# A change to a kernel

A Trainium2 kernel in raw Bass. Each change is traced through the code before it is run; then its result is given, and at the end why.

## The inputs

From the reference program:

~~~python
D_MODEL = 1024
BATCH = 1
SEQ = 512
DEPTH = 2
GRID_W = 64
CTX_LEN = 256
EPS = 1e-6
POOL_WINDOWS = (2, 4, 8, 16)
POOL_GROUPS = len(POOL_WINDOWS)
POOL_GROUP_DIM = D_MODEL // 8
POOL_WIDTH = POOL_GROUPS * POOL_GROUP_DIM
SGU_HEADS = 4
SGU_HEAD_DIM = D_MODEL // 8
SGU_WIDTH = SGU_HEADS * SGU_HEAD_DIM
CHUNK = 128
AB_IN = 2 * POOL_WIDTH + 3 * SGU_WIDTH
AB_MIX = POOL_WIDTH + SGU_WIDTH
FNET_HEADS = 4
FNET_HEAD_DIM = D_MODEL // 8
FNET_WIDTH = FNET_HEADS * FNET_HEAD_DIM
MLA_HEADS = 8
QK_NOPE = 64
QK_ROPE = 32
V_DIM = 64
Q_LORA = D_MODEL // 4
KV_LORA = D_MODEL // 8
MLA_WIDTH = MLA_HEADS * V_DIM
CD_IN = 2 * FNET_WIDTH + Q_LORA + KV_LORA + QK_ROPE + MLA_WIDTH
CD_MIX = FNET_WIDTH + MLA_WIDTH
ROPE_AXIS = QK_ROPE // 2
ROPE_BASE = 10000.0
Q_BLOCK = 128
ALPHA = (2 * DEPTH) ** 0.25
BETA = (8 * DEPTH) ** -0.25
N_EVEN = (DEPTH + 1) // 2
N_ODD = DEPTH // 2
CHUNK_2 = 64
HEAD_DIM = 64
N_HEADS_TOTAL = D_MODEL // HEAD_DIM
N_HEADS_B = N_HEADS_TOTAL // 4
def setup_inputs(seed=0):
    out = dict(first_inputs(seed))
    for name, value in second_inputs(seed + 1).items():
        if name != "x":
            out[name + "_2"] = value
    return out
def setup_inputs(seed=0):
    import zlib
    import numpy as np
    out = dict(_drawn_inputs(seed))
    spreads = {}
    factors = {'ctx': 8.0,
     'c_ctx': 5.279,
     'ab_b_mod': 8.0,
     'ab_pool_scale': 8.0,
     'ab_sgu_b': 8.0,
     'cd_b_mod': 8.0,
     'cd_q_norm': 8.0,
     'cd_kv_norm': 8.0,
     'cd_w_q_up': 6.632,
     'diff_lambda_k1_2': 8.0,
     'rel_bias_2': 2.681}
    for name, (base, spread) in spreads.items():
        noise = np.random.default_rng([zlib.crc32(name.encode()), seed]).standard_normal(out[name].shape)
        drawn = base * np.exp(spread * noise) if base else spread * noise
        out[name] = __import__('jax').numpy.asarray(drawn.astype(out[name].dtype))
    for name, factor in factors.items():
        out[name] = (out[name] * factor).astype(out[name].dtype)
    return out
~~~

## The kernel

This version passes the check below. Parts that the changes do not touch are left out, as marked.

~~~python
from contextlib import ExitStack
import math
import numpy as np
import concourse.bass as bass
from concourse import mybir
F32 = mybir.dt.float32
F32R = mybir.dt.float32r
ACT = mybir.ActivationFunctionType
ALU = mybir.AluOpType
AX = mybir.AxisListType
P = 128
D = 1024
KT = D // P
L = 512
# ... lines 15 to 18 left out
BANK = 512
# ... lines 20 to 46 left out
CD_PIECES = {n: divmod(i, 4) for i, n in enumerate((4, 6, 7, 8, 10, 12, 14, 15, 21, 22, 23, 24, 26, 27, 28, 30))}
LATE_MOD = [("ab_w_mod", c0) for c0 in range(2 * D, 3 * D, CW)] + [("cd_w_mod", c0) for c0 in range(0, 3 * D, CW)]
TAIL = 4
STARTS = {0: 0, 1: 512, 3: 896, 2: 1024}
# ... lines 51 to 56 left out
AB_STEPS.append(("end", 7))
MOD_BEHIND = {(1, 0, 0): (16,), (1, 0, 1): (17,), (1, 1, 0): (18, 19), (2, 0, 0): (20,), (2, 1, 0): (21,), (3, 0, 0): (22,), (3, 1, 0): (23,)}
for _i, _ch in enumerate((1, 2, 3, 4, 5, 8, 9)):
    if _ch < 9:
        AB_STEPS.append(("split", (2, 3, 4, 5, 8, 9)[_i]))
    for _j in range(2):
        for _r in range(2):
            AB_STEPS.append(("group", _ch, _j, _r))
            AB_STEPS += [("mod", n) for n in MOD_BEHIND.get((_ch, _j, _r), ())]
            if _ch in (4, 5) and _r == 0:
                AB_STEPS.append(("gate", _ch - 4, _j))
    AB_STEPS.append(("end", _ch))
AB_MID = [(kind, g, r) for kind in ("pool", "sgu") for r in range(2) for g in range(4)]
AB_TAIL = [("norm", "ab_x", 0), ("norm", "ab_x", 1), ("turn", "ab_x", 0), ("norm", "ab_x", 2), ("turn", "ab_x", 1), ("norm", "ab_x", 3),
           ("turn", "ab_x", 2), ("turn", "ab_x", 3), ("norm", "ab_c", 0), ("norm", "ab_c", 1)]
class Signal:
    def __init__(self, sem, step=1):
        self.sem, self.step, self.count, self.values = sem, step, 0, {}
    def mark(self, event):
        self.count += self.step
        self.values[event] = self.count
        return self.sem, self.step
    def __getitem__(self, event):
        return self.sem, self.values.get(event, 1)
    def top(self):
        return self.sem, max(1, self.count, *self.values.values(), 1)
class Tally:
    def __getattr__(self, name):
        return self
    def __call__(self, *args, **kwargs):
        return self
class Ring:
    def __init__(self, slots):
        self.slots, self.at = list(slots), 0
    def take(self):
        self.at += 1
        return self.slots[(self.at - 1) % len(self.slots)]
    def take_pair(self):
        if self.at % 2:
            self.take()
        b = self.take()
        self.take()
        return b
def weight_plan():
    plan, number = [], {}
    def add(key, *what):
        number[key] = len(plan)
        plan.append(what)
    for ch in (6, 0, 7, 1, 2, 3, 4, 5, 8, 9):
        add(("ab_in", ch), "ab_w_in", 0, "cols", ch * CW, CW, True)
    for c in range(4):
        add(("ab_out", c), "ab_w_out", 0, "rows", 256 * c, 2, True)
    for ch, (c0, n) in enumerate(CD_CHUNKS):
        add(("cd_in", ch), "cd_w_in", 0, "cols", c0, n, True)
    for c in range(2):
        add(("fnet", c), "cd_fnet_w", 0, "fnet", 256 * c, 256, True)
    for c in range(4):
        add(("cd", c), "cd_w_out", 0, "rows", 256 * c, 2, True)
    for layer in range(DEPTH):
        for f in (1, 2):
            if f == 2:
                for c, (_, pieces) in enumerate(MIX_CHUNKS):
                    add(("mix_in", layer, c), "w_in_2", layer, "pieces", pieces, CW, True)
                for c in range(4):
                    add((("mix", layer), c), "w_out_2", layer, "rows", 256 * c, 2, True)
            for c in range(FF // CW):
                add(("gate", f, layer, c), f"ffn{f}_w_gate_2", layer, "cols", c * CW, CW, True)
                add(("up", f, layer, c), f"ffn{f}_w_up_2", layer, "cols", c * CW, CW, True)
            for c in (*range(FT // 2 - 3), FT // 2 - 2, FT // 2 - 1, FT // 2 - 3):
                add((("ffn", f, layer), c), f"ffn{f}_w_down_2", layer, "rows", 256 * c, 2, True)
    return plan, number
def mix_streams():
    bands = [(h, t) for p in (0, 1) for t in range(NT) for h in (2 * p, 2 * p + 1)] + [(h, t) for t in range(NT) for h in (4, 5)]
    diffs = [(h, t) for p in (0, 1) for t in range(NT) for h in (2 * p, 2 * p + 1)]
    streams = {}
    for letter, name, items in (("a", "band_scores", bands), ("b", "band_turn", bands), ("c", "band_values", bands), ("d", "diff_scores", diffs),
                                ("e", "diff_weights", diffs), ("f", "diff_turn", diffs), ("g", "diff_values", diffs)):
        streams[letter] = [(name, i, *item) for i, item in enumerate(items)]
# ... lines 135 to 141 stand in the diff
    for c in range(2, len(MIX_CHUNKS)):
        dense.append(("chunk", c))
        if MIX_CHUNKS[c][0][0] == "V":
            dense += [("project_v", c, t, piece) for t in range(NT) for piece in range(2)]
            streams["k"] += [("keep_v", c, t) for t in range(NT)]
        else:
            dense += [("project", c, part, piece) for part in range(2) for piece in range(4)]
            streams["k"] += [("keep", c, part) for part in range(2)]
    streams["p"] = dense + [("projected",)] + [("out", t, c, h) for t in range(NT) for c in range(TAIL) for h in range(2)]
    streams["w"] = [("split", c + 1) for c in range(2, len(MIX_CHUNKS))] + [("split_out", 1), ("split_out", 2), ("split_out", 3), ("split_next",)]
    streams["x"] = [("stick_split", i) for i in range(3)]
    for letter, name, n in (("m", "assemble_norm", NT), ("l", "assemble_gain", NT), ("y", "out_end", NT), ("q", "square", NT - 1), ("r", "turn", NT - 1)):
        streams[letter] = [(name, t) for t in range(n)]
    streams["n"], streams["o"] = ([("assemble_turn", t, part) for t in range(NT)] for part in range(2))
    streams["v"] = [("widen",)]
    return streams
MIX_ENGINES = {"chunk": "pe", "project": "pe", "project_v": "pe", "keep": "act", "keep_v": "act", "projected": "pe", "out": "pe", "out_end": "act dve pool", "widen": "pe",
# ... lines 159 to 171 stand in the diff
            "xmxxlcccowwncmaalomymlnlcqcooynqrywqryr"),
    "pool": "stststmmymmqyqyqy",}
def mix_order(engine):
    at = {letter: iter([step for step in steps if engine in MIX_ENGINES[step[0]].split()]) for letter, steps in mix_streams().items()}
    order = [next(at[letter]) for letter in MIX_LETTERS[engine]]
    assert all(next(rest, None) is None for rest in at.values())
    return order
PLAN, CHUNK = weight_plan()
MIX_ORDER = {engine: mix_order(engine) for engine in MIX_LETTERS}
LATE_BAND = 20
BAND_ITEM = {(step[2], step[3]): step[1] for step in MIX_ORDER["dve"] if step[0] == "band_scores"}
DIFF_ITEM = {(step[2], step[3]): step[1] for step in MIX_ORDER["pe"] if step[0] == "diff_scores"}
def build(nc, A, out):
    ctx = ExitStack()
    names = [0]
    def sb(scope, name, shape, dt=F32):
        names[0] += 1
        return scope.enter_context(nc.sbuf_tensor(f"{name}_{names[0]}", shape, dt))
    with ctx:
        signals = []
        def signal(name, step=1):
            signals.append(Signal(ctx.enter_context(nc.semaphore(name)), step))
            return signals[-1]
        vecs_landed, ident_landed = signal("vectors_landed", 16), signal("ident_landed", 16)
        x_landed, ctx_landed = [signal(f"x_landed_{i}", 16) for i in range(NT)], signal("ctx_landed", 16)
        raw_landed = [signal(f"raw_landed_{i}", 16) for i in range(2)]
        mod_landed = [signal(f"mod_w_landed_{i}", 16) for i in range(8)]
        late_landed = [signal(f"late_mod_landed_{i}", 16) for i in range(3)]
        pool_w_landed, sgu_w_landed, sgu_b_landed = (signal(f"{n}_landed", 16) for n in ("pool_w", "sgu_w", "sgu_b"))
        pre_g_landed = signal("pre_g_landed", 16)
        count_landed, post_g_landed = signal("inv_count_landed", 16), signal("post_g_landed", 16)
        g_row_landed, b_row_landed = signal("g_row_landed", 16), signal("b_row_landed", 16)
        dft_d_landed, dft_l_landed, mla_landed = (signal(f"{n}_landed", 16) for n in ("dft_d", "dft_l", "mla"))
        band_landed, stick_landed = signal("band_bias_landed", 16), signal("stick_consts_landed", 16)
        lam_landed, dist_landed = signal("lambda_consts_landed", 16), signal("distances_landed", 16)
        stored = signal("stored", 16)
        psum_full = signal("psum_full")
        w_hi_made, silu_c_made, mod_row_made = signal("w_hi_made"), signal("silu_c_made"), signal("mod_row_made")
        scaled_act, h_hi_made, ab_kept = signal("scaled_by_act"), signal("h_hi_made"), signal("ab_kept")
        gb_silu, gate_row_made, normed = signal("gb_silu_made"), signal("gate_row_made"), signal("normed")
        cd_kept, squared, f_cs_made = signal("cd_kept"), signal("squared"), signal("f_cs_made")
        f_first_kept = signal("f_first_kept")
        v_made, k_made, q_made, keys_shared = (signal(n) for n in ("v_made", "k_made", "q_made", "keys_shared"))
        exp_made, probs_turned = signal("exp_made"), signal("probs_turned_by_act")
        silu_made, ff_hi_made, mix_kept = signal("silu_made"), signal("ff_hi_made"), signal("mix_kept")
        lam_exp, stick_copied, stick_step = signal("lambda_exp_made"), signal("stick_copied"), signal("stick_step_act")
        attn_kept = signal("attention_kept_by_act")
        ln_put = signal("ln_put")
        swap_zeroed, slots_zeroed, q_turned = signal("rope_swap_zeroed"), signal("zero_rows_made"), signal("q_rope_put")
        mod_sum_made, silu_zeroed = signal("mod_sum_made"), signal("silu_zeroed")
        cols_made, mod_made, w_lo_made = signal("cols_made"), signal("mod_made"), signal("w_lo_made")
        scale_made, part_made, h_lo_made = signal("one_plus_scale_made"), signal("scaled_by_dve"), signal("h_lo_made")
        sgu_w_turned, diag_made, v_stats = signal("sgu_w_turned"), signal("gate_diag_made"), signal("v_stats_made")
        v_normed, u_gated_made, mixed = signal("v_normed"), signal("u_gated_made"), signal("mixed")
        biased, residual, kept_dve = signal("variance_biased"), signal("residual_step"), signal("latent_kept_by_dve")
        rope_step, maxed, turned_dve = signal("rope_step"), signal("row_max_made"), signal("probs_turned_by_dve")
        summed, gated, ff_lo_made = signal("reciprocal_made"), signal("up_gated"), signal("ff_lo_made")
        stick_dve = signal("stick_step_dve")
        attn_put, lam_made, weighed = signal("attention_put"), signal("lambda_made"), signal("maps_weighed")
        biased_in, ob_step = signal("scores_biased"), signal("subln_step")
        pool_biased = signal("mean_biased_by_pool")
        consts_set, zeroed, pooled = signal("consts_set"), signal("pool_in_zeroed"), signal("pooled")
        rsqrt_made, ln_made, masked, stick_cut = (signal(n) for n in ("rsqrt_made", "ln_made", "band_masked", "stick_masked"))
        bank_of, freed = {}, {}
        psum = ctx.enter_context(nc.psum_tensor("psum", [P, 8 * BANK], F32))
        def bank(b, n=BANK, off=0):
            return psum[:, b * BANK + off:b * BANK + off + n]
        def full(event, n=BANK, off=0):
            return bank(bank_of.get(event, 0), n, off)
        def rows(event, p0, p1, n=BANK, off=0):
            b = bank_of.get(event, 0)
            return psum[p0:p1, b * BANK + off:b * BANK + off + n]
        raw = [sb(ctx, "raw", [P, 2048]) for _ in range(2)]
        w_split = [(sb(ctx, "w_hi", [P, 2048], F32R), sb(ctx, "w_lo", [P, 2048], F32R)) for _ in range(2)]
        X = sb(ctx, "X", [P, NT, D])
        probs_scope = ExitStack()
        sb(probs_scope, "first_blocks", [P, 4, L])
        probs = [sb(probs_scope, "probs", [P, LA]) for _ in range(2)]
# ... lines 250 to 345 left out
        q_c, k_c = (sb(mix, n, [P, 3, L]) for n in ("q_c", "k_c"))
# ... lines 347 to 369 left out
        for i in range(3):
            feature[i * P] = (q_a[:, i, :], 0.125)
            feature[384 + i * P] = (k_a[:, i, :], 1.0)
            feature[1920 + i * P] = (q_c[:, i, :], 0.125)
            feature[2304 + i * P] = (k_c[:, i, :], 1.0)
# ... lines 375 to 435 left out
        work_number = {event: i for i, event in enumerate(work_order)}
# ... lines 437 to 459 left out
        def sync_program(sp):
# ... lines 461 to 577 left out
            for layer in range(DEPTH):
                for s in (("ffn", 1, layer), ("mix", layer), ("ffn", 2, layer)):
# ... lines 580 to 584 left out
                    if s[0] == "mix":
# ... lines 586 to 595 left out
                        for i, name in enumerate(("q1", "k1", "q2", "k2")):
# ... lines 597 to 606 left out
        def tensor_program(pe):
            holder = {}
            rot = Ring(range(8))
            def claim(b, event):
                if b in holder:
                    pe.wait_ge(*freed.get(holder[b], (psum_full.sem, 1)))
                holder[b] = event
                bank_of[event] = b
                return b
            def done(m, event):
                m.then_inc(*psum_full.mark(event))
            def mm(o, lhsT, rhs, start, stop):
                return pe.matmul(o, lhsT, rhs, start=start, stop=stop, skip_group_check=True)
            def mm3(o, st_hi, st_lo, mv_hi, mv_lo, start, stop):
                mm(o, st_hi, mv_hi, start, False)
                mm(o, st_hi, mv_lo, False, False)
                return mm(o, st_lo, mv_hi, False, stop)
# ... lines 624 to 628 left out
            def project(event, w, j, n, hi, lo, off, width, ring):
                b = claim(ring.take(), event)
# ... lines 631 to 634 left out
            def project_tokens(event, w, n, hi, lo, t, ring):
                b = claim(ring.take(), event)
                for k in range(KT):
                    m = mm3(bank(b, n), tokens(hi, k, t * P, P), tokens(lo, k, t * P, P), w[0][:, k, :], w[1][:, k, :],
                            k == 0, k == KT - 1)
                done(m, event)
            def mod_product(n, w, b=None):
                event = ("modp", n)
                b = claim(rot.take() if b is None else b, event)
                for k in range(KT):
                    p0 = 32 * (k % 4)
                    m = mm(psum[p0:p0 + 32, b * BANK:b * BANK + CW], silu_c[:, k, :], w[:, k, :], k < 4, k > KT - 5)
                done(m, event)
            def mod_turn(n, b=None):
                event = ("modt", n)
                b = claim(rot.take() if b is None else b, event)
# ... lines 651 to 653 left out
                for j in range(2):
                    m = mm(bank(b, 2, 2 * j), mod_row[mod_turn_of(n) % 2][:, j * P:(j + 1) * P], mod_sum[:, :], True, True)
                done(m, event)
            def turn(kind, t, src, banks=None):
                for h in range(2):
                    b = claim(banks[h] if banks else rot.take(), (kind, t, h))
                    for k in range(4):
                        m = pe.transpose(bank(b, P, k * P), src[:, (4 * h + k) * P:(4 * h + k + 1) * P], ident[:, :])
                    done(m, (kind, t, h))
            def gate_row(event):
                b = claim(rot.take(), event)
                pe.wait_ge(*diag_made[event])
                done(mm(bank(b), ones[:, :], work_tile(event)[:, :], True, True), event)
            def rms_turn(s, t):
                for h in range(2):
# ... lines 669 to 671 left out
                    for j in range(4):
                        k = 4 * h + j
                        m = pe.transpose(bank(b, P, j * P), wide[1][:, k * P:(k + 1) * P], ident[:, :])
                    done(m, ("rt", s, t, h))
            def down_part(s, nk, hi, lo, c, i, off, ready, opens, halves=(0, 1)):
                w = weights((s, c))
                for h in halves:
# ... lines 679 to 681 left out
                    for kk in range(2):
                        k = 2 * c + kk
                        ready(i, k, h)
                        m = mm3(bank(b), tokens(hi, k, off, P), tokens(lo, k, off, P), w[0][:, kk, h * BANK:(h + 1) * BANK],
                                w[1][:, kk, h * BANK:(h + 1) * BANK], opens and kk == 0, False)
                return m
            def down(s, nk, hi, lo, ready, follow):
# ... lines 689 to 696 left out
                for i in range(NT):
                    order = last if i or chunks == TAIL else [last[0], last[2], last[3], last[1]]
                    for n, c in enumerate(order):
# ... lines 700 to 715 left out
            done(pe.transpose(bank(claim(0, "vecs"), NVEC), vec_rows[:, :], ident[0:NVEC, 0:NVEC]), "vecs")
            def features(p):
                for j in range(2):
                    b = claim(6 + j, ("xs", p, j))
                    for t in range(NT):
                        if p == 0:
                            pe.wait_ge(*x_landed[t]["all"])
                        m = pe.transpose(bank(b, P, t * P), X[:, t, (2 * p + j) * P:(2 * p + j + 1) * P], ident[:, :])
# ... lines 724 to 768 left out
            def close_turn(ring):
                if open_turn:
                    mod_turn(open_turn.pop(), ring.take())
            def late_product(n, w, ring):
                mod_product(n, w, ring.take())
# ... lines 774 to 776 left out
            for step in AB_STEPS:
                kind = step[0]
                if kind == "turn":
                    t = step[1]
                    turn("xt", t, CTX[:, t - NT, :], (near.take(), near.take()))
                elif kind == "v":
# ... lines 783 to 786 left out
                    if t % 2 == 0 or ch == 7:
                        b = claim(5 if ch == 6 else near.take(), ("v", ch, t + 1 if ch == 6 else t))
                    bank_of["v", ch, t] = b
                    for k in range(KT):
                        m = mm3(bank(b, CW, v_place(ch, t)), tokens(h_hi, k, t * P, P), tokens(h_lo, k, t * P, P), w[0][:, k, :], w[1][:, k, :],
# ... lines 792 to 798 left out
                elif kind == "sgu_w":
                    b = claim(near.take(), "sgu_w")
                    pe.wait_ge(*sgu_w_landed["all"])
                    for h in range(4):
                        m = pe.transpose(bank(b, P, h * P), sgu_w[:, h, :], ident[:, :])
# ... lines 804 to 817 left out
            def pool_group(g, r):
                off, n = RANGES[r]
                b = claim(mid.take(), ("pool", g, r))
                done(mm(bank(b, n), pool_w[:, g, :], pooled_in[:, g, PAD_OFF[r]:PAD_OFF[r] + n], True, True), ("pool", g, r))
            def sgu_group(hd, r):
                off, n = RANGES[r]
                b = claim(mid.take(), ("sgu", hd, r))
                for q in range(n // P):
                    m = mm(bank(b, P, q * P), v_norm[:, off // P + q, hd * P:(hd + 1) * P], sgu_wT[:, hd, :], True, True)
# ... lines 827 to 829 left out
            def out_part(s, c, i, off):
                w = weights(("ab_out", c))
                for h in range(2):
# ... lines 833 to 835 left out
                    for kk in range(2):
# ... lines 837 to 839 left out
                        m = mm3(bank(b), tokens(h_hi, k, off, P), tokens(h_lo, k, off, P), w[0][:, kk, h * BANK:(h + 1) * BANK],
# ... lines 841 to 895 left out
            def turn_q(t):
                b = claim(rot.take(), ("qt", t))
                pe.wait_ge(*kept_dve["q", t])
                for k in range(2):
                    m = pe.transpose(bank(b, P, k * P), work_tile(("q", t))[:, k * P:(k + 1) * P], ident[:, :])
                done(m, ("qt", t))
            def turn_kv(t):
                b = claim(rot.take(), ("kvt", t))
                pe.wait_ge(*kept_dve["kv", t])
                w = work_tile(("kv", t))
                pe.transpose(bank(b, P), w[:, 0:P], ident[:, :])
                done(pe.transpose(bank(b, P, P), w[:, P:2 * P], ident[:, :]), ("kvt", t))
# ... lines 908 to 927 left out
            def rope(event, src):
                b = claim(rot.take(), event)
                done(mm(bank(b), swap[:, :], src, True, True), event)
# ... lines 931 to 933 left out
            for blk in range(2):
                b = claim(rot.take(), ("qr", blk))
                for k in range(2):
                    m = mm(bank(b), q_turn[:, k, blk, :, :].rearrange("p g c -> p (g c)"), cqT[:, k, :], k == 0, k == 1)
# ... lines 938 to 940 left out
            def over_features(hd):
                for far_ in range(2):
                    b = claim(rot.take(), ("fcs", hd, far_))
                    for j in range(2):
                        t = 2 * far_ + j
                        m = mm(bank(b, 2 * P, 2 * P * j), f_in[:, hd, t * P:(t + 1) * P], dft_d[:, :], True, True)
# ... lines 947 to 951 left out
            for hd in range(4):
                if hd < 3:
                    over_features(hd + 1)
                b = claim(rot.take(), ("spec", hd))
                for odd in range(2):
                    pe.wait_ge(*f_cs_made[hd, odd])
                    for t in range(2):
                        for s in range(2):
                            m = mm(bank(b, L // 2, odd * (L // 2)), f_cs[hd % 2][:, odd, t, s * P:(s + 1) * P], dft_l[:, t, odd, s, :],
                                   t == s == 0, t == s == 1)
                done(m, ("spec", hd))
            for t in range(6):
                b = claim(rot.take(), ("vall", t))
                done(mm(bank(b), ckvT[:, t * P:(t + 1) * P], v_up[:, :], True, True), ("vall", t))
            def pair_keys(p):
                for r, (off, n) in enumerate(RANGES):
                    b = claim(rot.take(), ("keys", p, r))
                    done(mm(bank(b, n), k_up[:, p * P:(p + 1) * P], ckvT[:, off:off + n], True, True), ("keys", p, r))
            def pair_queries(p):
                b = claim(rot.take(), ("queries", p))
                for k in range(2):
                    m = mm(bank(b), q_nope[:, k, p * P:(p + 1) * P], cqT[:, k, :], k == 0, k == 1)
# ... lines 974 to 976 left out
            for c in range(2):
# ... lines 978 to 980 left out
                for j in range(2):
                    b = claim(rot.take(), ("fnet", 2 * c + j))
                    for k in range(4):
                        m = mm3(bank(b), w[0][:, k, j * P:(j + 1) * P], w[1][:, k, j * P:(j + 1) * P], spec_hi[:, k, :], spec_lo[:, k, :],
# ... lines 985 to 988 left out
            for n in range(len(seq) + 2):
                if n < len(seq):
# ... lines 991 to 1001 left out
                    for r, (off, width) in enumerate(RANGES):
                        claim(b + r, ("scores", hd, t, r))
                        m = mm(bank(b + r, width), qT[hd % 4][0:depth, t * P:(t + 1) * P], kT[hd % 4][0:depth, off:off + width], True, True)
                    done(m, ("scores", hd, t, 0))
                if 0 <= n - 1 < len(seq):
                    hd, t = seq[n - 1]
                    b = rot.take_pair()
                    for k in range(6):
# ... lines 1010 to 1013 left out
                        m = pe.transpose(bank(b + k // 4, P, (k % 4) * P), probs[(n - 1) % 2][:, k * P:(k + 1) * P], ident[:, :])
                    done(m, ("pturn", hd, t, 0))
                if 0 <= n - 2 < len(seq):
                    hd, t = seq[n - 2]
                    b = claim(rot.take(), ("pv", hd, t))
# ... lines 1019 to 1022 left out
                    for k in range(6):
                        for p0 in (0, 64):
                            m = mm(psum[p0:p0 + 64, b * BANK:b * BANK + 64], probsT[(n - 2) % 2][:, k * P + p0:k * P + p0 + 64],
# ... lines 1026 to 1031 left out
            def attn_turns():
                pe.wait_ge(*attn_put["mla", HEADS - 1, NT - 1])
                for t in range(NT):
                    b = claim(4 + t, ("attn", t))
                    for k in range(4):
                        m = pe.transpose(bank(b, P, k * P), o_mla[:, t, k * P:(k + 1) * P], ident[:, :])
# ... lines 1038 to 1045 left out
            def first_groups(s, groups, to):
                for half_ in range(2):
                    pe.wait_ge(*h_lo_made["rt", s, 2 * half_ + 1, 1])
                    for n, (event, key, j) in enumerate(groups):
# ... lines 1050 to 1070 left out
            def mixing(layer, before):
                s = ("mix", layer)
                proj, soft, stick = Ring([0, 1]), Ring([2, 3, 4]), Ring([5, 6, 7])
                first_groups(before, [(("feature", s, piece[0]), ("mix_in", layer, c), j)
                                      for c in range(2) for j, piece in enumerate(MIX_CHUNKS[c][1])], s)
                chunk = [None]
                def attend(v, h, t, b, pt):
                    for k in range(t + 1):
                        for p0 in (0, 64):
                            m = mm(psum[p0:p0 + 64, b * BANK:b * BANK + 64], pt[:, k * P + p0:k * P + p0 + 64], v[:, k, h * 64:(h + 1) * 64],
                                   k == 0, k == t)
                    return m
                def turn_probs(event, src, t):
                    b = claim(soft.take(), event)
                    for k in range(t + 1):
                        m = pe.transpose(bank(b, P, k * P), src[:, k * P:(k + 1) * P], ident[:, :])
                    done(m, event)
                def out_ready(i, k, h):
                    if h == 0 and k in (0, 3):
                        pe.wait_ge(*h_lo_made["ot", s, i, k // 3])
                    if h == 0 and k > 4 and i == 0:
                        pe.wait_ge(*h_lo_made["stick", s, k - 5])
                for step in MIX_ORDER["pe"]:
                    kind = step[0]
                    if kind == "chunk":
                        if chunk[0]:
                            end(chunk[0])
                        chunk[0] = ("mix_in", layer, step[1])
                        begin(chunk[0])
                    elif kind == "project":
                        _, c, j, piece = step
                        event, w = ("feature", s, MIX_CHUNKS[c][1][j][0], 0), weights(chunk[0])
                        b = bank_of[event] if piece else claim(proj.take(), event)
                        for k in range(2 * piece, 2 * piece + 2):
                            m = mm3(bank(b), w[0][:, k, j * P:(j + 1) * P], w[1][:, k, j * P:(j + 1) * P], h_hi[0][:, k, :], h_lo[0][:, k, :],
                                    k == 0, k == KT - 1)
                        if piece == 3:
                            done(m, event)
                    elif kind == "project_v":
                        _, c, t, piece = step
                        event, w = ("value", s, c, t), weights(chunk[0])
                        b = bank_of[event] if piece else claim(proj.take(), event)
                        for k in range(4 * piece, 4 * piece + 4):
                            m = mm3(bank(b, CW), tokens(h_hi, k, t * P, P), tokens(h_lo, k, t * P, P), w[0][:, k, :], w[1][:, k, :], k == 0,
                                    k == KT - 1)
                        if piece:
                            done(m, event)
                    elif kind == "projected":
                        end(chunk[0])
                    elif kind == "band_pair":
                        _, i, h, t = step
                        width = (t + 1) * P
                        pair = [claim(soft.take(), ("as", s, i + odd)) for odd in range(2)]
                        if t == 0:
                            pe.wait_ge(*mix_kept[s, 384 + P * (h // 2)])
                        for odd, b in enumerate(pair):
                            p0 = 64 * odd
                            done(mm(bank(b, width), q_a[p0:p0 + 64, h // 2, t * P:(t + 1) * P], k_a[p0:p0 + 64, h // 2, 0:width], True, True),
                                 ("as", s, i + odd))
                    elif kind == "band_turn":
                        _, i, h, t = step
                        pe.wait_ge(*exp_made["a", s, i])
                        turn_probs(("at", s, i), band_slot(i), t)
                    elif kind == "band_values":
                        _, i, h, t = step
                        b = claim(soft.take(), ("av", s, i))
                        if h in (0, 4):
                            pe.wait_ge(*mix_kept[s, "v", int(h == 4), t])
                        pe.wait_ge(*probs_turned["a", s, i])
                        done(attend(v_a, h, t, b, turned["a"][i % 2]), ("av", s, i))
                    elif kind == "diff_scores":
                        _, i, h, t = step
                        width = (t + 1) * P
                        for mp in range(2):
                            p0, blk = 32 * ((2 * h + mp) % 4), (2 * h + mp) // 4
                            b = claim(soft.take(), ("bs", s, i, mp))
                            if h % 2 == t == mp == 0:
                                pe.wait_ge(*mix_kept[s, 1408 + P * blk])
                            done(mm(bank(b, width), q_b[p0:p0 + 32, blk, t * P:(t + 1) * P], k_b[p0:p0 + 32, blk, 0:width], True, True), ("bs", s, i, mp))
                    elif kind == "diff_turn":
                        _, i, h, t = step
                        pe.wait_ge(*weighed["sum", s, i])
                        turn_probs(("bt", s, i), map0[i % 2], t)
                    elif kind == "diff_values":
                        _, i, h, t = step
                        b = claim(soft.take(), ("bv", s, i))
                        if h == 0:
# ... lines 1158 to 1176 stand in the diff
                        b = claim(stick.take(), ("csum", s, h, kt))
                        if kt == 0:
                            pe.wait_ge(*stick_cut[s, h])
                            pe.wait_ge(*stick_landed[layer])
                        m = mm(bank(b, L - kt * P), tri[:, :], soft_[:, STARTS[kt]:STARTS[kt] + L - kt * P], True, kt == 3)
                        for k2 in range(kt + 1, NT):
                            m = mm(bank(b, L - k2 * P, (k2 - kt) * P), ones[:, :], soft_[:, STARTS[k2]:STARTS[k2] + L - k2 * P], False, k2 == 3)
                        done(m, ("csum", s, h, kt))
                    elif kind == "stick_value_pair":
                        h = step[1]
                        pair = [claim(stick.take(), ("cv", s, h + odd)) for odd in range(2)]
                        pe.wait_ge(*mix_kept[s, "v", 1 if h < 2 else 2, NT - 1])
                        pe.wait_ge(*stick_step["weights", s, h])
                        pe.wait_ge(*stick_step["weights", s, h + 1])
                        for kt in range(NT):
                            for odd, b in enumerate(pair):
                                p0 = 64 * odd
                                m = mm(psum[p0:p0 + 64, b * BANK + kt * P:(b + 1) * BANK], v_c[:, kt, (h + odd) * 64:(h + odd + 1) * 64],
                                       stick_ring[odd][1][:, STARTS[kt]:STARTS[kt] + L - kt * P], kt == 0, kt == 3)
                                if kt == 3:
                                    done(m, ("cv", s, h + odd))
                    elif kind == "widen":
                        soft.slots = soft.slots + stick.slots
                    elif kind == "assemble_turn":
                        _, t, part = step
                        k0, k1 = ((0, 3), (3, 5))[part]
                        b = claim(soft.take(), ("ot", s, t, part))
                        if part == 0:
                            pe.wait_ge(*attn_put["a", s, max(BAND_ITEM[h, t] for h in range(6))])
                        else:
                            pe.wait_ge(*ob_step["done", s, t])
                        for k in range(k0, k1):
                            m = pe.transpose(bank(b, P, (k - k0) * P), o_tok[:, t, k * P:(k + 1) * P], ident[:, :])
                        done(m, ("ot", s, t, part))
                    elif kind == "out":
                        _, t, c, h = step
                        if c == h == 0:
                            soft.slots, soft.at = ([2, 3, 4, 5, 6, 7], [4, 5, 6, 7], [6, 7], [0, 1])[t], 0
                        if t == h == 0:
                            pe.wait_ge(*w_lo_made[s, c])
                        m = down_part(s, KT, h_hi, h_lo, c, t, t * P, out_ready, c == 0, (h,))
                        if h == 1 and c == TAIL - 1:
                            done(m, ("y", s, t))
                        elif h == 1 and t == NT - 1:
                            done(m, ("tail", s, c))
                        if h == 1 and t == NT - 1:
                            end((s, c))
                    elif kind == "turn":
                        rms_turn(s, step[1])
                rot.at = 0
            before = "cd"
            for layer in range(DEPTH):
                ffn(1, layer, before, True)
                mixing(layer, ("ffn", 1, layer))
                ffn(2, layer, ("mix", layer), layer + 1 < DEPTH)
                before = ("ffn", 2, layer)
        def scalar_program(act):
            def spare_free(key):
                s = key[0]
                if s == "ab_out":
                    act.wait_ge(*h_lo_made["pool", 3, 1])
                elif s == "cd":
                    act.wait_ge(*psum_full["queries", 3])
                    act.wait_ge(*rope_step["rope", 1])
                elif s[0] == "mix":
                    act.wait_ge(*h_lo_made["stick", s, 2])
                else:
                    act.wait_ge(*psum_full["chunk", s, 2 * (slot_of[key] - 2) + 1])
            def split_hi(key):
                c = CHUNK[key]
                nk, n = shape_of(c)
                act.wait_ge(*raw_landed[c % 2][c])
                if slot_of[key] < 2 and slot_before[key]:
                    act.wait_ge(*psum_full["used", slot_before[key]])
                elif slot_of[key] > 1:
                    spare_free(key)
                act.activation(split_tiles(key)[0][:, 0:nk * n], raw[c % 2][:, 0:nk * n], ACT.Copy).then_inc(*w_hi_made.mark(key))
# ... lines 1254 to 1464 left out
            def pair_keys(p):
                if p > 1:
                    act.wait_ge(*psum_full["scores", 2 * p - 3, NT - 1, 0])
                for r, (off, n) in enumerate(RANGES):
                    event = ("keys", p, r)
                    for hd in (2 * p, 2 * p + 1):
                        p0 = 64 * (hd % 2)
                        copy(kT[hd % 4][p0:p0 + NOPE, off:off + n], event, rows(event, p0, p0 + NOPE, n), k_made, (hd, r))
                    freed[event] = k_made[hd, r]
            def pair_queries(p):
                event = ("queries", p)
                for hd in (2 * p, 2 * p + 1):
                    p0 = 64 * (hd % 2)
                    copy(qT[hd % 4][p0:p0 + NOPE, :], event, rows(event, p0, p0 + NOPE), q_made, ("head", hd))
# ... lines 1479 to 1518 left out
            def first_groups(before, sinks, split_after):
                for half_ in range(2):
                    for n, sink in enumerate(sinks):
# ... lines 1522 to 1557 left out
            def mixing(layer, before):
                s = ("mix", layer)
                def put(c0, half_, off, n):
                    dst, scale = feature[c0]
                    event = ("feature", s, c0, half_)
                    copy(dst[:, off:off + n], event, full(event, n), mix_kept, (s, c0), scale=scale)
                sinks = [lambda half_, c0=c0: put(c0, half_, *HALVES[half_]) for c in range(2) for c0, _ in MIX_CHUNKS[c][1]]
                first_groups(before, sinks, CHUNK["mix_in", layer, 2])
                for step in MIX_ORDER["act"]:
# ... lines 1567 to 1577 left out
                    elif kind == "keep_v":
                        _, c, t = step
                        event, n = ("value", s, c, t), MIX_CHUNKS[c][0][1]
                        for dst, to, off, width in values[n]:
                            copy(dst[:, t, to:to + width], event, full(event, width, off), mix_kept, (s, "v", n, t))
# ... lines 1583 to 1610 left out
                    elif kind == "stick_scores":
# ... lines 1612 to 1614 left out
                        for part, (o, n) in enumerate(((0, 512), (512, 512), (1024, 256))):
                            for odd in range(2):
                                event = ("cs", s, h + odd, part)
                                copy(stick_ring[odd][1][:, o:o + n], event, full(event, n), stick_copied, (s, h + odd, part))
                    elif kind == "stick_log":
# ... lines 1620 to 1630 left out
                    elif kind == "stick_values":
                        h = step[1]
                        p0 = 64 * (h % 2)
                        event = ("cv", s, h)
                        copy(q_c[p0:p0 + 64, h // 2, :], event, rows(event, p0, p0 + 64), stick_step, ("values", s, h))
                    elif kind == "stick_split":
# ... lines 1637 to 1641 left out
                        act.activation(main_hi[:, 5 + i, :], q_c[:, i, :], ACT.Copy).then_inc(*h_hi_made.mark(("stick", s, i)))
                    elif kind == "assemble_turn":
                        _, t, part = step
                        k0, k1 = ((0, 3), (3, 5))[part]
                        event, n = ("ot", s, t, part), k1 - k0
# ... lines 1647 to 1668 left out
        def vector_program(dve):
# ... lines 1670 to 1909 left out
            for n, event in enumerate(AB_MID):
# ... lines 1911 to 2011 left out
            def fold_tokens(hd):
# ... lines 2013 to 2017 left out
                for odd, op in enumerate((ALU.add, ALU.subtract)):
                    dve.tensor_tensor(f_cs[hd % 2][:, odd, :, :].rearrange("p t n -> p (t n)"), f_first[hd % 2][:, :], full(event),
                                      op).then_inc(*f_cs_made.mark((hd, odd)))
# ... lines 2021 to 2097 left out
            def first_groups(before, sinks, split_after):
                for half_ in range(2):
                    for n, sink in enumerate(sinks):
# ... lines 2101 to 2127 left out
            def mixing(layer, before):
# ... lines 2129 to 2143 left out
                for step in MIX_ORDER["dve"]:
# ... lines 2145 to 2217 left out
                    elif kind == "stick_abs":
# ... lines 2219 to 2223 left out
                    elif kind == "stick_mask":
# ... lines 2225 to 2229 left out
                    elif kind == "stick_sums":
                        _, h, kt = step
                        z = stick_ring[h % 2][1]
                        event, width, o = ("csum", s, h, kt), L - kt * P, STARTS[kt]
                        if kt == 0:
                            dve.wait_ge(*stick_cut[s, h])
                        dve.wait_ge(*psum_full[event])
                        dve.tensor_tensor(z[:, o:o + width], z[:, o:o + width], full(event, width), ALU.subtract).then_inc(*stick_dve.mark(("sums", s, h, kt)))
                        freed[event] = stick_dve["sums", s, h, kt]
# ... lines 2239 to 2253 left out
                    elif kind == "assemble_turn":
                        _, t, part = step
                        k0, k1 = ((0, 3), (3, 5))[part]
                        event, n, at = ("ot", s, t, part), k1 - k0, slice(t * P, (t + 1) * P)
# ... lines 2258 to 2265 left out
                        dve.tensor_tensor(ov, ov, sub_g[:, :].unsqueeze(1).broadcast_to([P, 4, 64]), ALU.mult).then_inc(*ob_step.mark(("done", s, t)))
                    elif kind == "stick_split":
                        i = step[1]
                        split_lo_of(("stick", s, i), main_lo[:, 5 + i, :], q_c[:, i, :], main_hi[:, 5 + i, :])
# ... lines 2270 to 2282 left out
        def gpsimd_program(pool):
# ... lines 2284 to 2293 left out
            for g, window in enumerate(POOL_WINDOWS):
# ... lines 2295 to 2305 left out
                for r, (off, n) in enumerate(RANGES):
# ... lines 2307 to 2343 left out
            for layer in range(DEPTH):
                for s in (("ffn", 1, layer), ("mix", layer), ("ffn", 2, layer)):
# ... lines 2346 to 2349 left out
                    if s[0] == "mix":
                        pool.wait_ge(*band_landed[layer])
                        pool.memset(band_bias[0:64, :, 192:256], NEG).then_inc(*masked.mark(s))
                        for step in MIX_ORDER["pool"]:
                            if step[0] == "stick_mask":
# ... lines 2355 to 2359 left out
                                for kt in range(NT):
                                    o = STARTS[kt]
# ... lines 2362 to 2439 left out
~~~

## The check

Each version is built for the chip and then run in the instruction-level simulator with its race detector on. The run must end, and the outputs must be finite and agree with the reference within bounds. A version can fail by a data race, a semaphore race, a deadlock, NaN or inf, wrong values, a read of memory that it has not written, or a refusal by the build. The simulator fills memory that was never written with NaN and refuses most reads of bytes that still belong to an earlier tile. The race detector takes semaphore waits and drains, with what follows from them, as order. Queue order serves between TensorE's matmuls and transposes, except in the row-tile case below; on another engine it does not order a compute instruction's write after an earlier compute instruction's read, whatever the distance. It also counts as data races, when nothing orders them, two engines on one PSUM bank and 32-partition quadrant, reads included; two matmuls from different row tiles of one tiling mode into one bank and quadrant; and two Pool instructions in which different Q7 cores both read or both write the same 16 partitions, the cores being counted from each operand's start partition. A wait on an engine's compute instruction covers its earlier compute instructions. Most reads of SBUF or PSUM bytes last written under another tensor's name are refused, padding included.

## Change 1, to the kernel above

~~~diff
--- before.py
+++ after.py
@@ -135,7 +135,7 @@
     streams["a"] = [step for i in range(0, len(bands), 2) for step in [("band_pair", *streams["a"][i][1:]), *streams["a"][i:i + 2]]]
     for letter, heads in (("s", (0, 2, 4)), ("t", (1, 3, 5))):
         streams[letter] = [step for h in heads for step in
-                           [("stick_scores", h)] * (letter == "s") + [("stick_abs", h), ("stick_log", h), ("stick_mask", h)] +
+                           ([("stick_part", h, part) for part in range(3)] + [("stick_scores", h)]) * (letter == "s") + [("stick_abs", h), ("stick_log", h), ("stick_mask", h)] +
                            [("stick_sums", h, kt) for kt in range(NT)] + [("stick_exp", h)] + [("stick_value_pair", h)] * (letter == "s") +
                            [("stick_values", h)]]
     dense, streams["k"] = [], []
@@ -159,13 +159,13 @@
                "split": "act dve", "split_out": "act dve", "stick_split": "act dve", "split_next": "act dve",
                "band_pair": "pe", "band_scores": "act dve", "band_turn": "pe act", "band_values": "pe dve",
                "diff_scores": "pe act dve", "diff_weights": "dve", "diff_turn": "pe act", "diff_values": "pe act",
-               "stick_scores": "pe act", "stick_abs": "dve", "stick_log": "act", "stick_mask": "dve pool", "stick_sums": "pe dve",
+               "stick_part": "pe", "stick_scores": "act", "stick_abs": "dve", "stick_log": "act", "stick_mask": "dve pool", "stick_sums": "pe dve",
                "stick_exp": "act", "stick_value_pair": "pe", "stick_values": "act", "assemble_norm": "dve pool", "assemble_gain": "dve", "assemble_turn": "pe act dve",
                "square": "act dve pool", "turn": "pe act dve"}
 MIX_LETTERS = {
-    "pe": ("vsaappppbppbppppappbbppppcpcappppppppppcbcppcppttbppssbpdtpptppdfppadpssppsppcpppbpsfbpppccpppabppppcppdpbafbdpppppcssgt"
-            "tgttpffgdpcsspdpppcsdfsppbbpppgappppfdggfdppdfpfdgpgpppfcdggppfdgcstbfdbggastfdccttssfabbsccabbgnfgccbbpcpaogcppnppppppn"
-            "bobppppppccooprpppnpppppppprppppr"),
+    "pe": ("vaapspspspbppbppppappbbppppcpcappppppppppcbcppcppttbppssbpdtpptppdfppadpssppsppcpppbpspspsfbpccpppabppppcppdpbafbdpppppc"
+           "ssgttgttpffgdpcsspdpppcsdfspspsbbpppgappppfdggfdppdfpfdgpgpppfcdggppfdgcstbfdbggastfdccttssfabbsccabbgnfgccbbpcpaogcppnp"
+           "pppppnbobppppppccooprpppnpppppppprppppr"),
     "act": ("saawkkatkkabbwkswkkaabbkbwkaakbkbddktfwsskkwkatsbadfksbkktwkkababdkdbgwfaktggffdksawkstsddtsbbfgkkfdgdgfwddggakfffaxgggf"
             "ddkwbfggxbfaaddtsbbfaastbbxngaafbgbwownyagaonbbqyoonqyrwqryr"),
     "dve": ("aataswaaawsccwtcacctwastsdtetddsswacewatssaatecccwdeadasscettttwdscsdcewdtseetaasddeeddewecddcseetdaatsdttcesscwaaeccaan"
@@ -1158,19 +1158,19 @@
                             pe.wait_ge(*mix_kept[s, "v", 3, t])
                         pe.wait_ge(*probs_turned["b", s, i])
                         done(attend(v_b, h, t, b, turned["b"][i % 2]), ("bv", s, i))
-                    elif kind == "stick_scores":
-                        h = step[1]
-                        for part, (tiles, o) in enumerate((((0,), 0), ((1, 3), 512), ((2,), 1024))):
-                            pair = [claim(stick.take(), ("cs", s, h + odd, part)) for odd in range(2)]
-                            if part == 0:
-                                pe.wait_ge(*mix_kept[s, 2304 + P * (h // 2)])
-                            for kt in tiles:
-                                for odd, b in enumerate(pair):
-                                    p0 = 64 * odd
-                                    m = mm(bank(b, L - kt * P, STARTS[kt] - o), k_c[p0:p0 + 64, h // 2, kt * P:(kt + 1) * P],
-                                           q_c[p0:p0 + 64, h // 2, kt * P:L], True, True)
-                                    if kt == tiles[-1]:
-                                        done(m, ("cs", s, h + odd, part))
+                    elif kind == "stick_part":
+                        _, h, part = step
+                        tiles, o = (((0,), 0), ((1, 3), 512), ((2,), 1024))[part]
+                        pair = [claim(stick.take(), ("cs", s, h + odd, part)) for odd in range(2)]
+                        if part == 0:
+                            pe.wait_ge(*mix_kept[s, 2304 + P * (h // 2)])
+                        for kt in tiles:
+                            for odd, b in enumerate(pair):
+                                p0 = 64 * odd
+                                m = mm(bank(b, L - kt * P, STARTS[kt] - o), k_c[p0:p0 + 64, h // 2, kt * P:(kt + 1) * P],
+                                       q_c[p0:p0 + 64, h // 2, kt * P:L], True, True)
+                                if kt == tiles[-1]:
+                                    done(m, ("cs", s, h + odd, part))
                     elif kind == "stick_sums":
                         _, h, kt = step
                         soft_ = stick_ring[h % 2][0]
~~~

### Trace

1. The hunks in order.
 - Hunk 1 (`mix_streams`): each even head of stream `s` gains three `("stick_part", h, part)` steps before `("stick_scores", h)`.
 - Hunk 2 (`MIX_ENGINES`): `stick_part` is on `pe`, and `stick_scores` drops from `pe act` to `act`.
 - Hunk 2 (`MIX_LETTERS["pe"]`): each PE score `s` becomes three, interleaved with `p`. The opening changes from `vsaap…` to `vaapspspsp…`. The `act`, `dve` and `pool` strings do not change.
 - Hunk 3 (`tensor_program`): the loop over `part` becomes one step per part. It touches `stick` banks 5, 6, 7, the events `("cs", s, h, part)` and `psum_full`.

2. Do the letters still consume each stream exactly? `mix_order` calls `next(at[letter])` and asserts that every iterator is empty. On PE the old `s` stream held, per even head, one score, four sums and one value pair: 6, so 18 over three heads. The new one holds 3+4+1 = 8, so 24, six more letters. The first two lines of the PE string stay full-width lines and the third grows from 33 to 39 letters, which is +6. For ACT, `stick_scores`, `stick_log`, `stick_exp` and `stick_values` remain, and `stick_part` is filtered out. DVE and Pool keep their lists. The lookups `BAND_ITEM` and `DIFF_ITEM` use other step names. No refusal shows here.

3. Does the body of one part match the old body? `tiles, o = (((0,), 0), ((1, 3), 512), ((2,), 1024))[part]` picks the same triples.
 - Part 0: kt 0, width 512, offset 0.
 - Part 1: kt 1 has width 384 at 512-512 = 0; kt 3 has width 128 at 896-512 = 384. Both fit 512 columns.
 - Part 2: kt 2, width 256 at 1024-1024 = 0.

 The wait on `mix_kept[s, 2304 + P * (h // 2)]` stays at part 0, and later parts follow it on the PE queue. Operands, partitions 0 and 64, and the `done` marks are unchanged. ACT still reads `full(event, n)` for 512, 512 and 256 columns. The two row tiles of a part go to two different banks of `pair`, so no row-tile conflict arises within a part. The values are sound.

4. Where do the opening steps of each layer's mixing place their banks? `proj, soft, stick = Ring([0, 1]), Ring([2, 3, 4]), Ring([5, 6, 7])` are fresh, each with `at` 0. Letter `v` is `("widen",)`, which runs `soft.slots = soft.slots + stick.slots`, so soft becomes [2,3,4,5,6,7].
 - On PE the `a` stream keeps only `band_pair`, because `band_scores` is `act dve`.
 - First `a`: `claim(soft.take(), ("as", s, i + odd))` with i = 0 takes banks 2 and 3.
 - Second `a`: i = 2 takes banks 4 and 5. So `("as", s, 3)` holds bank 5.
 - `p`: one projection piece, on a bank of `proj`.
 - First `s`: `stick_part` for h = 0, part 0. `stick.take()` gives 5 and then 6.

 The claim on bank 5 executes `pe.wait_ge(*freed.get(holder[b], ...))` with holder `("as", s, 3)`.

5. Compare the old opening `v s a a`. The stick scores took 5,6, then 7,5, then 6,7, before either band pair. The second band pair then took 4 and 5, and bank 5's holder was `("cs", s, 1, 1)`, freed by the first ACT step. That dependency ran from ACT's first step to PE. The new one runs from the reader of band item 3 to PE's first stick part, so the question is whether that reader can run without any stick score.

6. Who can free `("as", s, 3)`? `band_scores` belongs to `act dve` only; its lines are left out, so both engines are tested.
 - If ACT: its string opens `saaw…`. The first step is `stick_scores`, which copies `("cs", s, h + odd, part)` for parts 0, 1 and 2 of heads 0 and 1. Each copy reads what PE has yet to write, since PE is held at part 0. Band item 3 is the fourth `a` of ACT, far behind that step. ACT cannot reach it.
 - If DVE: its string opens `aataswa…`. With `band_pair` filtered out, the `a` steps are items 0, 1, then after `t` item 2, and after `s` and `w` item 3. The `t` stream's first step on DVE is `stick_abs` for h = 1. The wait inside it is in left-out lines. Its data are the head-1 scores in `stick_ring`, which ACT's `stick_copied` copies write. The version that passes must order that read after those copies, or the race detector would have caught it. The later `s`, `stick_abs` for h = 0, stands in front of item 3 in the same way.

7. Follow the cycle. PE waits at the bank 5 claim for the release of band item 3. That release sits behind `stick_abs` on DVE, or behind `stick_scores` on ACT. `stick_abs` needs ACT's copies. ACT's `stick_scores` needs `("cs", s, 0, 0)`, which PE issues only after the claim. The Trainium skill's overview describes each engine as having its own instruction stream, synchronised only through semaphores, so a wait at the head of one blocks what follows it there. Could item 3 be released by Pool? The Trainium skill's PSUM page says GpSimd cannot access PSUM, and `MIX_ENGINES` gives it no part in `band_scores`.

8. Could the fallback `(psum_full.sem, 1)` let the claim through? It applies only where `freed` has no entry for the holder. The event is consumed by band scores and the passing kernel reuses the soft banks under the same rule, so a true release is recorded. Were the fallback taken instead, PE would overwrite bank 5 before item 3 was read.

9. The other two places, briefly. At `bpspspsf` and `dfspspsbb` the parts sit around projection pieces on banks 0 and 1 only. The order of stick parts against band and diff steps there is as before, so the claims keep their old holders. No new cycle is evident.

10. Weighing: arithmetic, letter counts and bank widths hold. The opening order puts band item 3 in bank 5 ahead of the stick scores, while ACT and DVE both place stick work ahead of its release. The cycle does not depend on timing and arises at the first mixing block. The forecast is a deadlock, met before any wrong value could appear.

Verdict before the run: it deadlocks (chance of passing: 5 in 100).

### Result

The version deadlocked.

~~~text
DeadlockException: Deadlock detected!
simulate(): machine quiescent with 28 timeline(s) still parked — deadlock:
  core 0 I-16903: parked on SemWait { wait: SyncWait { sync_type: semaphore, id: 136, ant_name: Some("psum_full"), wait_mode: sem_ge_imm, wait_value: Some(415), wait_reg: None }, receive_overhead_ns: 8 }
  core 0 I-20241: parked on SemWait { wait: SyncWait { sync_type: semaphore, id: 160, ant_name: Some("stick_copied"), wait_mode: sem_ge_imm, wait_value: Some(6), wait_reg: None }, receive_overhead_ns: 7 }
  core 0 I-22591: parked on SemWait { wait: SyncWait { sync_type: semaphore, id: 190, ant_name: Some("stick_step_dve"), wait_mode: sem_ge_imm, wait_value: Some(3), wait_reg: None }, receive_overhead_ns: 35 }
[cut]
~~~

## Trying a fix

Steps 6 and 7 found this cycle. `stick_copied` at 6 matches the sixth copy, head 1 part 2. The waits for `psum_full` 415 and `stick_step_dve` 3 likely belong to ACT's first score copy and to work behind `stick_abs`. PE's own line is cut.

~~~diff
--- before.py
+++ after.py
@@ -164,5 +164,5 @@
                "square": "act dve pool", "turn": "pe act dve"}
 MIX_LETTERS = {
-    "pe": ("vaapspspspbppbppppappbbppppcpcappppppppppcbcppcppttbppssbpdtpptppdfppadpssppsppcpppbpspspsfbpccpppabppppcppdpbafbdpppppc"
+    "pe": ("vspspspaapbppbppppappbbppppcpcappppppppppcbcppcppttbppssbpdtpptppdfppadpssppsppcpppbpspspsfbpccpppabppppcppdpbafbdpppppc"
            "ssgttgttpffgdpcsspdpppcsdfspspsbbpppgappppfdggfdppdfpfdgpgpppfcdggppfdgcstbfdbggastfdccttssfabbsccabbgnfgccbbpcpaogcppnp"
            "pppppnbobppppppccooprpppnpppppppprppppr"),
~~~

All three parts now claim banks 5, 6 and 7 before band item 3 takes bank 5, as in the passing order, and they stay split around projection work. Letter counts hold, and the three steps moved ahead of the band pairs mark nothing on `psum_full`. The risk is a left-out wait in `begin`, or a later interleaving whose projection needs a keep behind ACT's stick scores; counting ACT's `k` letters suggests enough come earlier. Chance of passing: 88 in 100.

The patched version passed the check.

The run confirms that the new order of the first letters ends the deadlock, in the simulator and not on a chip. The patch cures the fault and keeps the split into parts. It gives up band pairs ahead of stick parts. In the forecast, "mark nothing on `psum_full`" holds of the first two `p` steps, a chunk step and a first piece. It holds of the third only if chunk 2 is not a value chunk, which the left-out `MIX_CHUNKS` decides, since `project_v` marks at its second piece. Each stick part does mark it. The attributions called likely rest on left-out lines.

## Why change 1 failed

The rule, from `claim` in the code: a claim waits for the last holder's release, and that release comes in the releasing engine's own order. Before the change, the stick parts came before the band pairs, so the wait ran from ACT's first step to PE. The Trainium skill's hang page names unsatisfiable semaphore waits as a cause of hangs, so a chip would hang too (not run).

The trace in hindsight. The forecast was right, by the real cause. Steps 4 to 7 decided it.

Step 4 is false at "one projection piece, on a bank of `proj`": `dense` opens each chunk with `("chunk", c)`, so the first `p` is that step and claims no bank there. The bank count is unaffected.

Step 6 rested on left-out lines for the wait in `stick_abs`; the wait for `stick_copied` at 6 supports it. Step 8 guessed that a release is recorded; the deadlock agrees. Step 9's later placements are kept by the patched version, so they close no cycle in the simulator.

To carry over. When a change reorders one engine's steps over rings that share PSUM banks, replay the claims from the ring's start. For each new holder, check that its release does not stand, on the releasing engine, behind work that needs the claiming step or a later step of the claiming engine.
